# A change to a kernel

A Trainium2 kernel in raw Bass. Each change is traced through the code before it is run; then its result is given, and at the end why.

## The inputs

From the reference program:

~~~python
D_MODEL = 1024
BATCH = 1
SEQ = 256
DEPTH = 2
GRID_W = 64
CTX_LEN = 256
HEAD_DIM = 64
ROPE_THETA = 10000.0
NORM_EPS = 1e-6
Q_BLOCK = 128
NEG_INF = -1e30
ADA_CHUNKS = 6
NA_HEADS = 8
NA_WIN_H = 8
NA_WIN_W = 16
DIFF_HEADS = 4
DIFF_V_DIM = 2 * HEAD_DIM
GQA_Q_HEADS = 8
GQA_KV_HEADS = 2
GQA_GROUP = GQA_Q_HEADS // GQA_KV_HEADS
MLA_HEADS = 8
MLA_NOPE = 64
MLA_ROPE = 32
MLA_QK = MLA_NOPE + MLA_ROPE
MLA_V = 64
MLA_Q_RANK = 256
MLA_KV_RANK = 128
D_FF = 2816
N_EXPERTS = 8
TOP_K = 2
D_FF_EXPERT = 3584
MOE_BLOCK = 128
N_EVEN = (DEPTH + 1) // 2
N_ODD = DEPTH // 2
EVEN_COLS = (NA_HEADS * HEAD_DIM, NA_HEADS * HEAD_DIM, NA_HEADS * HEAD_DIM,
             DIFF_HEADS * 2 * HEAD_DIM, DIFF_HEADS * 2 * HEAD_DIM, DIFF_HEADS * DIFF_V_DIM)
ODD_COLS = (GQA_Q_HEADS * HEAD_DIM, GQA_KV_HEADS * HEAD_DIM, GQA_KV_HEADS * HEAD_DIM,
            MLA_Q_RANK, MLA_KV_RANK, MLA_ROPE)
EVEN_IN = sum(EVEN_COLS)
ODD_IN = sum(ODD_COLS)
~~~

The reference program's inputs, by name, type and shape:

~~~text
x: float32 [1, 256, 1024]
c: float32 [1, 1024]
ctx: float32 [1, 256, 1024]
c_ctx: float32 [1024]
ada_w: float32 [2, 1024, 6144]
ada_b: float32 [2, 6144]
norm1_g: float32 [2, 1024]
norm2_g: float32 [2, 1024]
ev_w_in: float32 [1, 1024, 3072]
ev_w_out: float32 [1, 1024, 1024]
na_q_g: float32 [1, 64]
na_k_g: float32 [1, 64]
na_rpb: float32 [1, 8, 15, 31]
diff_q_g: float32 [1, 64]
diff_k_g: float32 [1, 64]
diff_lq1: float32 [1, 64]
diff_lk1: float32 [1, 64]
diff_lq2: float32 [1, 64]
diff_lk2: float32 [1, 64]
diff_subln_g: float32 [1, 128]
ffn_w_gate: float32 [1, 1024, 2816]
ffn_w_up: float32 [1, 1024, 2816]
ffn_w_down: float32 [1, 2816, 1024]
od_w_in: float32 [1, 1024, 1184]
od_w_out: float32 [1, 1024, 1024]
gqa_q_g: float32 [1, 64]
gqa_k_g: float32 [1, 64]
mla_cq_g: float32 [1, 256]
mla_w_uq: float32 [1, 256, 768]
mla_ckv_g: float32 [1, 128]
mla_w_ukv: float32 [1, 128, 1024]
mla_q_g: float32 [1, 96]
mla_k_g: float32 [1, 96]
moe_router: float32 [1, 1024, 8]
moe_w1: float32 [1, 8, 1024, 3584]
moe_w3: float32 [1, 8, 1024, 3584]
moe_w2: float32 [1, 8, 3584, 1024]
~~~

## The kernel

This version passes the check below. Parts that the changes do not touch are left out, as marked.

~~~python
import math
from contextlib import ExitStack
import numpy as np
import concourse.bass as bass
from concourse import mybir
F32 = mybir.dt.float32
F32R = mybir.dt.float32r
I32 = mybir.dt.int32
ALU = mybir.AluOpType
ACT = mybir.ActivationFunctionType
AX = mybir.AxisListType
P = 128
# ... lines 13 to 24 left out
FT = D_FF // P
# ... lines 26 to 43 left out
NUF = 4 * (FT // 2) + 4 * 8
UF = 2
# ... lines 46 to 100 left out
def build_kernel(nc, a, out):
    with ExitStack() as ctx:
# ... lines 103 to 255 left out
        at = {nj: g for g, nj in enumerate(order)}
# ... lines 257 to 296 left out
        for nm in ("n00", "n01", "n10"):
            norm[nm] = {k: sem(f"{nm}_{k}") for k in ("square", "summed", "root", "scaled", "ready")}
# ... lines 299 to 302 left out
        proj = {}
        for nm in ("L0", "L1"):
            proj[nm] = {k: sem(f"proj{nm}_{k}") for k in
                        ("done", "squared", "reduced", "root", "taken", "rotated", "turned", "stored")
                        + (("keys_scaled", "rotary_ready") if nm == "L1" else ())}
        att = {}
        for nm in ("A0", "A1"):
            att[nm] = {k: sem(f"att{nm}_{k}") for k in
# ... lines 311 to 313 left out
        for nm in ("O0", "O1"):
            outp[nm] = {k: sem(f"out{nm}_{k}") for k in ("done", "added")}
# ... lines 316 to 321 left out
        f_used = sem("ffn_unit_used")
# ... lines 323 to 378 left out
        gate_at, up_at, down_at = {}, {}, {}
        for nm, js in (("F0", range(0, 6)), ("D0", range(0, 4)), ("F0", range(6, 11)), ("D0", range(4, 8))):
            for j in js:
                assert first_unit(nm, j) == len(unit_src)
                for q in range(2):
                    for z in range(2):
                        cs = slice(q * P, (q + 1) * P)
                        if nm == "F0":
                            w = slot3(at[nm, j], 256)[:, KT * z:KT * (z + 1), cs]
                            (gate_at, up_at)[z][len(unit_src)] = 2 * j + q
# ... lines 389 to 394 left out
        assert len(unit_src) == NUF
# ... lines 396 to 399 left out
        def unit_parts(u):
# ... lines 401 to 403 left out
            return tuple(b[u % UF][:, 0:n].rearrange("p (k n) -> p k n", n=P) for b in (uhi, ulo))
# ... lines 405 to 409 left out
        for n, nj in enumerate(dsum):
            released[at[nj]] = (acc_rd, n + 1)
        for j in range(6):
            released[at["W0", j]] = (proj["L0"]["done"], 4 * j + 4)
        released[at["A0a", 3]] = (proj["L0"]["done"], 24)
# ... lines 415 to 417 left out
        for j in range(11):
            released[at["F0", j]] = (f_lo, first_unit("F0", j) + 4)
        for j in range(8):
            released[at["D0", j]] = (f_lo, first_unit("D0", j) + 4)
        def head_unit(kind, g, t, lhs, w, width, bank, **kw):
            return dict(kind=kind, g=g, t=t, lhs=lhs, w=w, width=width, bank=bank, **kw)
        def v3(ap, b):
            return ap.rearrange("p (a b) -> p a b", b=b)
        def piece(g, i):
            return rslot(g)[:, i * FU:(i + 1) * FU]
        def piece_hi(c, i):
            if c % 2 == 1:
                return ring3r[:, i * FU:(i + 1) * FU]
            return fsa[:, i, :] if i < 3 else scr_hi[:, :]
        def piece_lo(c, i):
            return ring012r[:, slot_of(at["W0", c]), i * FU:(i + 1) * FU]
        def o_piece(h, i):
            return piece(at["O0", h], i)
        def o_piece_hi(h, i):
            return (o0wh if h else ring012r[:, slot_of(at["F0", 0]), :])[:, i * FU:(i + 1) * FU]
        def o_piece_lo(h, i):
            return ring012r[:, slot_of(at["O0", h]), i * FU:(i + 1) * FU]
        outl = hidh[:, 0:KT, :]
        units = {"L0": [], "L1": []}
        nv = 0
        for j in range(6):
            for t in range(4):
                u = len(units["L0"])
                g = at["W0", j]
                un = dict(g=g, t=t, chunk=j, width=512, bank=u % 4, last=(t == 3), copies=[], groups=[])
                if j in (2, 5):
                    c0 = 0 if j == 2 else 512
                    un["copies"] = [(V0[:, t, c0:c0 + 512], ps[u % 4][:, :])]
                else:
                    q = {0: 0, 1: 1, 3: 2, 4: 3}[j]
                    nm = ("na_q_g", "na_k_g", "diff_q_g", "diff_k_g")[q]
                    tb = tn[nv % 3]
                    un["sq"] = ps[u % 4][:, :]
                    un["groups"] = [dict(src=v3(ps[u % 4][:, :], HD), sq=(0, 512), nh=8, hd=HD, dst=v3(tb, HD),
                                         gain=vv(nm), outs=[v3(tb, HD)],
                                         rope=(rope_of(64, t) + (0, 64)) if (q >= 2 and t < 2) else None)]
                    un["turn"] = [tb[:, c * P:(c + 1) * P] for c in range(4)]
                    un["store"] = (QT0[q][:, :, t * P:(t + 1) * P], P)
                    nv += 1
# ... lines 462 to 471 stand in the diff
            tb = tn[v % 3]
            ts = slice(t * P, (t + 1) * P)
            un = dict(c=c, t=t, bank=b, copies=[], groups=[], needs=0)
            if c in (0, 1, 2):
                g = at["W1", c]
                width = (512, 512 if t < 2 else 256, 160)[c]
                wv = slot3(g, 512) if c < 2 else rslot(g)[:, 0:KT * 160].rearrange("p (a b) -> p a b", b=160)
                un.update(lhs=[hT[:, k, ts] for k in range(KT)], w=[wv[:, k, 0:width] for k in range(KT)])
            else:
                g = at["U1", 0]
            un["g"] = g
            if c == 0:
                un["groups"] = [dict(src=v3(ps[b][:, :], HD), sq=(0, 512), nh=8, hd=HD, dst=v3(tb, HD),
                                     gain=vv("gqa_q_g"), outs=[v3(tb, HD)], rope=rope_of(64, t) + (0, 64))]
                un["turn"] = [tb[:, i * P:(i + 1) * P] for i in range(4)]
                un["store"] = (QcT[:, :, ts], P)
            elif c == 1:
                kb = kn[:, v % 3, :]
                dup = tb[:, 0:256].rearrange("p (v c d) -> p c v d", c=2, d=HD)
                un["copies"] = [(Vc[:, t, :], ps[b][:, 128:256])]
                un["groups"] = [dict(src=v3(ps[b][:, 0:128], HD), sq=(0, 128), nh=2, hd=HD, dst=v3(kb, HD),
                                     gain=vv("gqa_k_g"), outs=[dup[:, 0], dup[:, 1]],
                                     rope=(rope_of(64, t) + (0, 64)) if t < 2 else None)]
                un["turn"] = [tb[:, 0:128], tb[:, 128:256]]
                un["store"] = (KcT[:, :, ts], P)
                if t < 2:
                    cq = tb[:, 256:512].unsqueeze(1)
                    un["groups"].append(dict(src=ps[b][:, 256:512].unsqueeze(1), sq=(256, 512), nh=1, hd=256,
                                             dst=cq, gain=vv("mla_cq_g"), outs=[cq], rope=None))
                    un["turn"] += [tb[:, 256:384], tb[:, 384:512]]
                    un["store2"] = (cqT[:, :, ts], 2)
            elif c == 2:
                ck = tb[:, 0:128].unsqueeze(1)
                un["copies"] = [(krt[:, t, :], ps[b][:, 128:160])]
                un["groups"] = [dict(src=ps[b][:, 0:128].unsqueeze(1), sq=(0, 128), nh=1, hd=128, dst=ck,
                                     gain=vv("mla_ckv_g"), outs=[ck], rope=None)]
                un["turn"] = [tb[:, 0:128]]
                un["store"] = (ckvT[:, ts].unsqueeze(1), P)
            elif c == "q":
                width = 384
                qb = tb[:, 0:384].rearrange("p (h d) -> p h d", d=MLA_QK)
                un.update(lhs=[cqT[:, k, ts] for k in range(2)], w=[uqw[:, k, hh * 384:(hh + 1) * 384] for k in range(2)],
                          needs=step_of[1, t, 0] + 1)
                un["groups"] = [dict(src=ps[b][:, 0:384].rearrange("p (h d) -> p h d", d=MLA_QK), sq=(0, 384), nh=4,
# ... lines 516 to 519 left out
            else:
# ... lines 521 to 523 left out
                un.update(lhs=[ckvT[:, ts]], w=[ukvw[:, hh * 512:(hh + 1) * 512]], needs=step_of[2, t, 0] + 1)
# ... lines 525 to 529 left out
            un["sq"] = pv[:, :, 0:64] if c == "kv" else ps[b][:, 0:width]
            if c == "kv":
# ... lines 532 to 536 left out
            units["L1"].append(un)
        for c in range(3):
            released[at["W1", c]] = (proj["L1"]["done"], 1 + max(x for x, q in enumerate(sequence) if q[0] == c))
        released[at["U1", 0]] = (proj["L1"]["done"], 1 + max(x for x, q in enumerate(sequence) if q[0] in ("q", "kv")))
        for us in units.values():
            v = 0
            for un in us:
                un["x"] = next(i for i, o in enumerate(us) if o is un)
# ... lines 545 to 548 left out
        N1 = len(units["L1"])
        LAGT = 2
        def att_plan(layer):
            diffs, heads = [], []
            tiles = range(4) if layer == 0 else range(2)
            for t in tiles:
# ... lines 555 to 557 left out
                for p in range(4):
# ... lines 559 to 572 left out
                    else:
                        kv = p // 2
                        diffs.append(dict(kind="head", t=t, nk=nk, col=p * P, last=(p == 3), half=0,
                                          q=[QcT[r, p, qs] for r in (lo, hi)], k=[KcT[r, kv, :] for r in (lo, hi)],
                                          bias=[None, None],
                                          v=[[Vc[:, kt, kv * 64:kv * 64 + 64] for kt in kts]] * 2))
# ... lines 579 to 584 left out
            if layer == 0:
                for t, where in enumerate((22, 25, 28, 31)):
# ... lines 587 to 618 left out
        def _(sp):
# ... lines 620 to 632 left out
            for g, (nm, j) in enumerate(order):
# ... lines 634 to 705 left out
        def _(pool):
# ... lines 707 to 710 left out
            def rotate(nm):
                s = proj[nm]
                for un in units[nm]:
                    if not un["groups"]:
                        continue
                    if un.get("c") == "kv":
                        continue
                    pool.wait_ge(s["taken"], un["x"] + 1)
                    for gr in un["groups"]:
                        nh, hd = gr["nh"], gr["hd"]
                        gb = gr["gain"].unsqueeze(1).to_broadcast([P, nh, hd])
                        if gr["rope"] is None:
                            for o in gr["outs"]:
                                ch.after(pool.tensor_tensor(o, gr["dst"], gb, ALU.mult))
                            continue
                        cos, sin, r0, rl = gr["rope"]
                        if un.get("c") != "q":
                            ch.after(pool.tensor_tensor(gr["dst"], gr["dst"], gb, ALU.mult))
                        q = rl // 4
                        x = gr["dst"][:, :, r0:r0 + rl]
                        va = ra[:, 0:nh * rl].rearrange("p (h d) -> p h d", d=rl)
                        vb = rb[:, 0:nh * rl].rearrange("p (h d) -> p h d", d=rl)
                        pool.tensor_tensor(va, x, cos.unsqueeze(1).to_broadcast([P, nh, rl]), ALU.mult)
                        x4 = x.rearrange("p h (a c q) -> p h a c q", a=2, c=2)
                        b4 = vb.rearrange("p h (a c q) -> p h a c q", a=2, c=2)
                        s4 = sin.rearrange("p (a c q) -> p a c q", a=2, c=2)
                        for c in range(2):
                            for ax in range(2):
                                ins = pool.tensor_tensor(b4[:, :, ax, c, :], x4[:, :, ax, 1 - c, :],
                                                         s4[:, ax, c, :].unsqueeze(1).to_broadcast([P, nh, q]), ALU.mult)
                        ch.after(ins)
                        for o in gr["outs"]:
                            ch.after(pool.tensor_tensor(o[:, :, r0:r0 + rl], va, vb, ALU.add))
                    pool.sem_inc(s["rotated"], 1)
                    if un.get("c") == 2:
                        t = un["t"]
                        kr = krt[:, t, :]
                        ins = pool.tensor_tensor(kr, kr, vv("mla_k_g")[:, MLA_NOPE:MLA_QK], ALU.mult)
                        if t < 2:
                            ch.after(ins)
                            cos, sin = rope_of(32, t)
                            va, vb = ra[:, 0:32], rb[:, 0:32]
                            pool.tensor_tensor(va, kr, cos, ALU.mult)
                            x4 = kr.rearrange("p (a c q) -> p a c q", a=2, c=2)
                            b4 = vb.rearrange("p (a c q) -> p a c q", a=2, c=2)
                            s4 = sin.rearrange("p (a c q) -> p a c q", a=2, c=2)
                            for c in range(2):
                                ins = pool.tensor_tensor(b4[:, :, c, :], x4[:, :, 1 - c, :], s4[:, :, c, :], ALU.mult)
# ... lines 759 to 765 stand in the diff
                    i = jb["pair"]
                    pool.wait_ge(s["inverse"], i + 1)
                    for e in range(2 if jb["kind"] == "head" else 1):
                        c = (2 * i + e) % 64
                        pr = prob[2 * (i % 3) + e][:, 0:jb["nk"]]
                        pool.tensor_scalar(pr, pr, rsum[:, c:c + 1], 1.0, ALU.mult, ALU.mult).then_inc(s["scaled"], 1)
            rotate("L0")
            rp = a["rpb"]
            pool.wait_ge(proj["L0"]["done"], 20)
            for rr in range(2):
                for h in range(8):
                    off = (h * RPB_DR + 1 - rr) * RPB_ROW + GRID_W - 1
                    pool.dma_start(bt[rr * 64:rr * 64 + 64, h, :, :],
                                   bass.AP(rp.tensor, off, [[2 * GRID_W - 2, 64], [RPB_ROW, 6], [1, 64]])).then_inc(s_bt, 16)
            att_pool("A0")
            pool.wait_ge(att["A0"]["turned"], plans["A0"]["banks"])
            pool.memset(zeros, 0.0).then_inc(z_set, 1)
            for f in range(FT):
                pool.wait_ge(f_hh, f + 1)
                if f == 10:
                    pool.wait_ge(s_zero, 128)
                pool.tensor_tensor(hidl[:, kept(f), :], hbuf[f % 2], hidh[:, kept(f), :].bitcast(F32), ALU.subtract)\
                    .then_inc(f_hl, 1)
            rotate("L1")
            att_pool("A1")
            for hh in range(2):
                pool.wait_ge(tok_sc, hh + 1)
                hs = htok[:, 1, hh * 512:(hh + 1) * 512]
                pool.tensor_tensor(hs, hs, shift_b[:, hh * 512:(hh + 1) * 512], ALU.add).then_inc(tok_rd, 1)
            pool.wait_ge(tok_rd, 4)
            pool.wait_ge(s_zero, 128)
            pool.wait_ge(idx_rd, 1)
            for t in range(2):
                for c in range(2):
                    pool.indirect_dma_start(xs, bass.IndirectOffsetOnAxis(ap=slot_i[:, c, t:t + 1], axis=0),
                                            htok[:, t, :], None).then_inc(xs_rd, 16)
            pool.wait_ge(items_rd, 1)
            last_n = pool.value_load(nit[0:1, 0:1], min_val=NE - 1, max_val=NE * ROUNDS - 1)
            pool.wait_ge(y_st, last_n * 16 + 16)
            pool.sem_inc(y_all, 1)
            pool.wait_ge(y_all, 1)
            pool.wait_ge(xs_rd, 64)
            pool.wait_ge(bidx_rd, 1)
            for t in range(2):
                for c in range(2):
# ... lines 811 to 817 left out
        def _(act):
# ... lines 819 to 830 left out
            def proj_act(nm, between=lambda x: None):
                s = proj[nm]
# ... lines 833 to 854 left out
                def store(un):
# ... lines 856 to 864 left out
                    ins.then_inc(s["stored"], 1)
                us = units[nm]
                for x in range(len(us) + (3 if nm == "L0" else 1)):
# ... lines 868 to 871 left out
                    if late and nm == "L1":
# ... lines 873 to 945 left out
            def weights_hi(c, i):
# ... lines 947 to 949 left out
                if c >= 2:
                    act.wait_ge(proj["L0"]["done"], 4 * (c - 2) + 4)
# ... lines 952 to 963 left out
                    act.wait_ge(ada_tr, RING + c)
                    act.activation(adar0, ps[6][:, :], ACT.Copy).then_inc(ada_row, 1)
                if x % 4 >= 2 and c < 5:
                    for i in (2 * (x % 4) - 4, 2 * (x % 4) - 3):
                        weights_hi(c + 1, i)
            proj_act("L0", between)
            def output_hi(h, i):
                if i == 0:
                    g = at["O0", h]
                    act.wait_ge(slot_full[slot_of(g)], 16 * loads_upto(g))
                act.activation(o_piece_hi(h, i), o_piece(h, i), ACT.Copy).then_inc(o_hi, 1)
            def between(i):
                if i in (4, 6, 8, 10):
                    output_hi(0, (i - 4) // 2)
            att_act("A0", between)
            for i in range(4):
                output_hi(1, i)
            def unit_high(u):
                g, w = unit_src[u]
                if u % 4 == 0:
                    act.wait_ge(slot_full[slot_of(g)], 16 * loads_upto(g))
                if u >= UF and u not in first_parts:
                    act.wait_ge(f_used, u - UF + 1)
                act.activation(unit_parts(u)[0], w, ACT.Copy).then_inc(f_hi, 1)
            for d in range(KT):
                if d == 5:
                    for u in range(3):
                        unit_high(u)
                if d == 6:
                    unit_high(3)
                    act.activation(rt8[:, 1, 0:1], eps[:, 0:1], ACT.Sqrt)
                act.wait_ge(outp["O0"]["added"], d + 1)
                for c in range(2):
                    tc = slice(c * S_LAT, (c + 1) * S_LAT)
                    ins = act.activation(xa0[:, d, tc], xT[:, d, tc], ACT.Copy, scale=amod[:, 0, 1, d, c:c + 1])
                ins.then_inc(n_xa, 1)
            act.wait_ge(norm["n01"]["summed"], 1)
            act.activation(rt8[:, 0, 0:4], ps[6][:, 0:4], ACT.Sqrt, bias=eps[:, 0:1], scale=1.0 / D)\
               .then_inc(norm["n01"]["root"], 1)
            for k in range(KT):
                act.wait_ge(norm["n01"]["scaled"], k + 1)
                for c in range(2):
                    tc = slice(c * S_LAT, (c + 1) * S_LAT)
                    act.activation(hTh[:, k, tc], hraw[:, k, tc], ACT.Identity, bias=ada[:, 0, 24 + k, c:c + 1])\
# ... lines 1008 to 1019 stand in the diff
                    for c in range(2):
                        tc = slice(c * S_LAT, (c + 1) * S_LAT)
                        ins = act.activation(xa0[:, n - KT, tc], xT[:, n - KT, tc], ACT.Copy,
                                             scale=amod[:, 1, 0, n - KT, c:c + 1])
                    ins.then_inc(n_xa, 1)
                    if n == 2 * KT - 2:
                        act.activation(rt8[:, 1, 0:1], eps[:, 0:1], ACT.Sqrt)
                if u - UF in gate_at:
                    f = gate_at[u - UF]
                    act.wait_ge(f_used, u - UF + 1)
                    if f >= 2:
                        act.wait_ge(mul_rd, 2 + f - 1)
                    act.activation(sq[f % 2], ps[2 * (f % 2)][:, :], ACT.Silu).then_inc(silu_rd, 1)
            act.wait_ge(norm["n10"]["summed"], 1)
            act.activation(rt8[:, 0, 0:4], ps[6][:, 0:4], ACT.Sqrt, bias=eps[:, 0:1], scale=1.0 / D)\
               .then_inc(norm["n10"]["root"], 1)
            for c in range(2):
                for k in range(KT):
                    act.wait_ge(norm["n10"]["scaled"], KT * c + k + 1)
                    hv = hT[:, k, c * S_LAT:(c + 1) * S_LAT]
                    act.activation(hv, hv, ACT.Identity, bias=ada[:, 1, k, c:c + 1]).then_inc(norm["n10"]["ready"], 1)
                if c == 0:
                    act.wait_ge(sb_mm, 1)
                    for hh in range(2):
                        act.activation(shift_b[:, hh * 512:(hh + 1) * 512], ps[2 + hh][:, :], ACT.Copy).then_inc(sb_rd, 1)
                    act.activation(ro[:, 7, 1, :], ps[6][:, NE:2 * NE], ACT.Copy).then_inc(sb_rd, 1)
            store = proj_act("L1")
            def between(i):
                if i < 2:
                    store(units["L1"][N1 - 2 + i])
            att_act("A1", between)
            def unit_hi(u, base):
                if u % 4 == 0:
                    c = u // 4
                    full = 112 * (u // NU) + 16 * ((c % MCH) // MRING + 1)
                    act.wait_ge(mslot_full[c % MRING], full if base is None else base * 112 + full)
                act.activation(whi[:, u % URING, :], mslot[(u // 4) % MRING][:, (u % 4) * UNIT:(u % 4 + 1) * UNIT],
                               ACT.Copy).then_inc(m_hi, 1)
            for d in range(KT):
                act.wait_ge(outp["O1"]["added"], d + 1)
                act.activation(xa[:, d, :], xT[:, d, 0:S_LAT], ACT.Copy, scale=amod[:, 1, 1, d, 0:1]).then_inc(xa_rd, 1)
                if d == 3:
                    act.wait_ge(outp["O1"]["done"], 4)
                for u in ((0, 1), (2, 3), (4, 5), (6,))[d - 3] if 3 <= d < 7 else ():
# ... lines 1064 to 1110 left out
        def _(dve):
# ... lines 1112 to 1154 left out
                ch.after(dve.scalar_tensor_tensor(out=amod[:, l, w, :, 0:nc_], in0=ada[:, l, 24 * w + 8:24 * w + 16, 0:nc_],
                                                  scalar=1.0, in1=ng[:, w, l, :].unsqueeze(2).to_broadcast([P, KT, nc_]),
                                                  op0=ALU.add, op1=ALU.mult))
            def norm_recip(nm, nt):
                dve.wait_ge(norm[nm]["root"], 1)
                ch.after(dve.reciprocal(rstd[:, 0:nt], rt[:, 0:nt]))
            def proj_dve(nm, between=lambda x: None):
                s, us = proj[nm], units[nm]
                def take(x, un):
                    if un["copies"]:
                        if un["groups"]:
                            dve.wait_ge(s["squared"], un["v"] + 1)
                        else:
                            dve.wait_ge(s["done"], x + 1)
                        for d, sr in un["copies"]:
                            ins = dve.tensor_copy(d, sr)
                        if not un["groups"]:
                            ins.then_inc(s["taken"], 1)
                def reduce(un):
                    if un["groups"]:
                        v = un["v"]
                        dve.wait_ge(s["squared"], v + 1)
                        if un.get("c") == 2:
                            dve.tensor_reduce(sskr[:, un["t"]:un["t"] + 1], sq[v % 2][:, 128:160], AX.X, ALU.add)
                        o = 0
                        for gr in un["groups"]:
                            lo, hi = gr["sq"]
                            ins = dve.tensor_reduce(ss[:, v % 4, o:o + gr["nh"]],
                                                    sq[v % 2][:, lo:hi].rearrange("p (h d) -> p h d", d=gr["hd"]),
                                                    AX.X, ALU.add)
                            o += gr["nh"]
                        ins.then_inc(s["reduced"], 1)
                        if un.get("c") == 2:
                            dve.wait_ge(s["reduced"], v + 1)
                            dve.tensor_scalar(krb[:, un["t"]:un["t"] + 1], sskr[:, un["t"]:un["t"] + 1], 1.0 / MLA_QK, EPS,
                                              ALU.mult, ALU.add)
                def second(un):
                    v = un["v"]
                    dve.wait_ge(s["root"], v + 1)
                    nh = sum(gr["nh"] for gr in un["groups"])
                    ch.after(dve.reciprocal(rs8[:, v % 4, 0:nh], rt8[:, v % 4, 0:nh]))
                    if v >= 3:
                        dve.wait_ge(s["turned"], v - 2)
                    if un.get("c") == "kv":
                        gr = un["groups"][0]
# ... lines 1200 to 1206 stand in the diff
                        return
                    o = 0
                    for gr in un["groups"]:
                        ins = dve.tensor_tensor(gr["dst"], gr["src"],
                                                rs8[:, v % 4, o:o + gr["nh"]].unsqueeze(2)
                                                .to_broadcast([P, gr["nh"], gr["hd"]]), ALU.mult)
                        o += gr["nh"]
                        if un.get("c") == "q":
                            ch.after(ins)
                            ins = dve.tensor_tensor(gr["dst"], gr["dst"],
                                                    gr["gain"].unsqueeze(1).to_broadcast([P, gr["nh"], gr["hd"]]), ALU.mult)
                    ins.then_inc(s["taken"], 1)
                pend = None
                for x, un in enumerate(us):
                    if pend is not None:
                        second(pend)
                        pend = None
                    if nm == "L0":
                        take(x, un)
                    reduce(un)
                    if nm == "L1":
                        take(x, un)
                    if un["groups"]:
                        pend = un
                    between(x)
                if pend is not None:
                    second(pend)
            def output_low(h, i):
                dve.wait_ge(o_hi, 4 * h + i + 1)
                dve.tensor_tensor(o_piece_lo(h, i), o_piece(h, i), o_piece_hi(h, i).bitcast(F32), ALU.subtract)\
                   .then_inc(o_lo, 1)
            def att_dve(nm):
                s, pl = att[nm], plans[nm]
                for i in range(NSTEP[nm] + 1):
                    jb = job_at(pl, i)
                    if is_pair(jb):
                        n = jb["pair"]
                        for e in range(2):
                            c = (2 * n + e) % 64
                            bank = ps[jb["sbank"] + e]
                            dve.wait_ge(s["score"], 2 * n + e + 1)
                            if jb["bias"][e] is not None:
                                b3 = bank[:, 0:S_LAT].rearrange("p (r c) -> p r c", c=GRID_W)
                                ch.after(dve.tensor_tensor(b3, b3, jb["bias"][e], ALU.add))
                            dve.tensor_reduce(nmx[:, c:c + 1], bank[:, 0:jb["nk"]], AX.X, ALU.max, negate=True)\
# ... lines 1252 to 1395 left out
                    dve.wait_ge(take_rd, 13)
                    mod(1, 0)
                for k in (2 * (v % 4), 2 * (v % 4) + 1):
                    for z in range(conds(n)):
                        acc_step(n, k, z)
            dve.sem_inc(mul_rd, 2)
            for i in range(4):
                output_low(1, i)
            s, o = norm["n01"], outp["O0"]
            for d in range(KT):
                dve.wait_ge(o["done"], d + 1)
                for c in range(2):
                    tc = slice(c * S_LAT, (c + 1) * S_LAT)
                    ins = dve.scalar_tensor_tensor(out=xT[:, d, tc], in0=ps[d % 4][:, tc], scalar=ada[:, 0, 16 + d, c:c + 1],
                                                   in1=xT[:, d, tc], op0=ALU.mult, op1=ALU.add)
                ins.then_inc(o["added"], 1)
                dve.wait_ge(o["added"], d + 1)
                x = xT[:, d, :]
                if d == KT - 1:
                    dve.tensor_tensor(sq[1], x, x, ALU.mult).then_inc(s["square"], 1)
                    break
                ch.after(dve.tensor_tensor(sq[min(d, 1)], x, x, ALU.mult))
                if d == KT - 2:
                    dve.tensor_tensor(sq[0], sq[0], sq[1], ALU.add).then_inc(s["square"], 1)
                    dve.wait_ge(s["square"], 1)
                elif d:
                    ch.after(dve.tensor_tensor(sq[0], sq[0], sq[1], ALU.add))
                if d == 3:
                    modulate(0)
                for u in {4: (0,), 5: (1, 2), 6: (3,)}.get(d, ()):
                    unit_low(u)
            dve.wait_ge(s["root"], 1)
            dve.reciprocal(rs8[:, 0, 0:4], rt8[:, 0, 0:4]).then_inc(n_inv, 1)
            dve.wait_ge(n_rows, 1)
            for k in range(KT + 1):
                if k < KT:
                    dve.wait_ge(n_xa, k + 1)
                    dve.tensor_tensor(hraw[:, k, :], xa0[:, k, :], ps[7][:, :], ALU.mult).then_inc(s["scaled"], 1)
                for c in range(2 if k else 0):
                    tc = slice(c * S_LAT, (c + 1) * S_LAT)
                    dve.wait_ge(s["ready"], 2 * (k - 1) + c + 1)
                    dve.scalar_tensor_tensor(out=hTl[:, k - 1, tc], in0=hraw[:, k - 1, tc],
                                             scalar=ada[:, 0, 24 + k - 1, c:c + 1], in1=hTh[:, k - 1, tc].bitcast(F32),
                                             op0=ALU.add, op1=ALU.subtract).then_inc(n01_low, 1)
            unit_low(4)
# ... lines 1441 to 1450 stand in the diff
                if u - UF - 1 in down_at:
                    n = down_at[u - UF - 1]
                    d = n % KT
                    dve.wait_ge(f_used, u - UF)
                    for c in range(2):
                        tc = slice(c * S_LAT, (c + 1) * S_LAT)
                        ins = dve.scalar_tensor_tensor(out=xT[:, d, tc], in0=ps[4 + n % 2][:, tc],
                                                       scalar=ada[:, 0, 40 + d, c:c + 1], in1=xT[:, d, tc],
                                                       op0=ALU.mult, op1=ALU.add)
                    ins.then_inc(dn_add, 1)
                    if n >= KT:
                        dve.wait_ge(dn_add, n + 1)
                        x = xT[:, d, :]
                        s = norm["n10"]["square"]
                        if d == KT - 1:
                            dve.tensor_tensor(sq[1], x, x, ALU.mult).then_inc(s, 1)
                        else:
                            ch.after(dve.tensor_tensor(sq[min(d, 1)], x, x, ALU.mult))
                        if d == KT - 2:
                            dve.tensor_tensor(sq[0], sq[0], sq[1], ALU.add).then_inc(s, 1)
                            dve.wait_ge(s, 1)
                        elif 0 < d < KT - 1:
                            ch.after(dve.tensor_tensor(sq[0], sq[0], sq[1], ALU.add))
                if 5 <= u < NUF:
                    unit_low(u)
                if u >= 4:
                    modulate(u - 1)
            s = norm["n10"]
            dve.wait_ge(s["root"], 1)
            dve.reciprocal(rs8[:, 0, 0:4], rt8[:, 0, 0:4]).then_inc(n_inv, 1)
            dve.wait_ge(n_rows, 2)
            for c in range(2):
                tc = slice(c * S_LAT, (c + 1) * S_LAT)
                for k in range(KT):
                    dve.wait_ge(n_xa, KT + k + 1)
                    dve.tensor_tensor(hT[:, k, tc], xa0[:, k, tc], ps[7][:, tc], ALU.mult).then_inc(s["scaled"], 1)
            proj_dve("L1")
            att_dve("A1")
            def unit_lo(u, base):
                dve.wait_ge(m_hi, u + 1 if base is None else base * NU + (u + 1))
                dve.tensor_tensor(wlo[:, u % URING, :], mslot[(u // 4) % MRING][:, (u % 4) * UNIT:(u % 4 + 1) * UNIT],
                                  whi[:, u % URING, :].bitcast(F32), ALU.subtract).then_inc(m_lo, 1)
            for d in range(KT):
                dve.wait_ge(outp["O1"]["done"], d + 1)
                dve.scalar_tensor_tensor(out=xT[:, d, 0:S_LAT], in0=ps[d % 2][:, 0:S_LAT], scalar=ada[:, 1, 16 + d, 0:1],
# ... lines 1496 to 1628 left out
        def _(pe):
# ... lines 1630 to 1682 left out
            def proj_pe(nm, between=lambda x: None):
                s, us = proj[nm], units[nm]
                def turn(un):
                    v = un["v"]
                    if un.get("c") == "kv":
# ... lines 1688 to 1690 left out
                    if v >= 2:
                        pe.wait_ge(s["stored"], v - 1)
                    for c, src in enumerate(un["turn"]):
# ... lines 1694 to 1696 left out
                for x in range(len(us) + (LAGT if nm == "L0" else 0)):
                    if x < len(us):
# ... lines 1699 to 1716 left out
                        if nm == "L1":
# ... lines 1718 to 1725 left out
                            elif un["needs"]:
                                pe.wait_ge(s["stored"], un["needs"])
                            else:
                                pe.wait_ge(norm["n10"]["ready"], KT if un["t"] < 2 else 2 * KT)
                        if nm == "L1" and x >= 2:
# ... lines 1731 to 1839 left out
            pe.wait_ge(proj["L0"]["stored"], NV["L0"])
            pe.wait_ge(proj["L0"]["taken"], len(units["L0"]))
# ... lines 1842 to 1866 left out
            def gate_first():
                pe.wait_ge(f_lo, 4)
                for k in range(KT):
                    pe.wait_ge(n01_low, 2 * k + 2)
                    for u in range(4):
# ... lines 1872 to 1874 left out
                        if k == KT - 1:
                            ins.then_inc(f_used, 1)
            def gate_up(c, nq, i=None):
                for q in range(2):
                    f = 2 * c + q
                    pe.wait_ge(mul_rd, f + 1 if i is None else i * 4 + (f + 1))
                    for z in range(2):
# ... lines 1882 to 1887 left out
                        ins.then_inc(f_used, 1)
                    if q == 0:
                        ada_sum(c - 1 if c < 6 else c + 1, nq, i)
            def down(half):
                f0, nf = half * HALF_T[0], HALF_T[half]
                for j in range(4 * half, 4 * half + 4):
                    for q in range(2):
                        n = 2 * j + q
                        if n >= 2:
                            pe.wait_ge(dn_add, n - 1)
                        for z in range(2):
                            u = first_unit("D0", j) + 2 * q + z
                            pe.wait_ge(f_lo, u + 1)
                            pe.wait_ge(f_hl, f0 + (z + 1) * nf // 2)
                            wh, wl = unit_parts(u)
                            for k in range(nf // 2):
                                fk = z * nf // 2 + k
                                ins = split3(ps[4 + n % 2][:, :], wh[:, k, :], wl[:, k, :], hidh[:, fk, :],
                                             hidl[:, fk, :], fk == 0, fk == nf - 1)
                            ins.then_inc(f_used, 1)
                        if q == 0 and j in (0, 4):
                            ada_sum(12 if j else 5, 1 if j else 2)
                    if j in (1, 5):
                        ada_sum(6 if j == 1 else 13, 1)
            gate_first()
            gate_up(1, 2)
            with pe.Fori(0, 2) as i:
                for j in range(2):
                    gate_up(2 + j, 2, i)
            down(0)
            with pe.Fori(0, 2) as i:
                for j in range(2):
                    gate_up(6 + j, 1, i)
            gate_up(10, 1)
            down(1)
            pe.wait_ge(take_rd, 20)
            for k in range(KT):
                row = ada[:, 1, 24 + k, 0:1].to_broadcast([P, P])
                pe.matmul(ps[2 + k // 4][:, (k % 4) * P:(k % 4 + 1) * P], row, ident, start=True, stop=True)
                ins = pe.matmul(ps[6][:, NE:2 * NE], row, rtr[:, k, :], start=(k == 0), stop=(k == KT - 1))
            ins.then_inc(sb_mm, 1)
            norm_pe("n10", 2)
            def between(x):
                if x == 1:
                    pe.wait_ge(sb_rd, 3)
# ... lines 1933 to 1939 stand in the diff
                elif i == LAG_TURN:
                    pe.wait_ge(proj["L1"]["stored"], N1)
            def between(i):
                if i < 2:
                    turn(units["L1"][N1 - 2 + i])
            att_pe("A1", ahead, between)
            def router_tile(d):
                pe.wait_ge(xa_rd, d + 1)
                for t in range(2):
                    ts = slice(t * P, (t + 1) * P)
                    pe.transpose(ps[2 + 2 * t + d // 4][:, (d % 4) * P:(d % 4 + 1) * P], xa[:, d, ts], ident)
                    ins = pe.matmul(ps[6][:, t * NE:(t + 1) * NE], xa[:, d, ts], rtr[:, d, :], start=(d == t == 0), stop=False)
                if d == KT - 1:
                    pe.wait_ge(xs_sq, 1)
                    for t in range(2):
                        ins = pe.matmul(ps[6][:, 2 * NE + t:2 * NE + t + 1], sq[0][:, t * P:(t + 1) * P], ones[:, 0:1],
                                        start=False, stop=(t == 1))
                    ins.then_inc(tok_t, 1)
            def between(d):
                if d >= 1:
                    router_tile(d - 1)
            out_pe("O1", "A1", S_LAT, 2, between)
            router_tile(KT - 1)
            pe.wait_ge(rt_sel, 1)
            up = cv("upper")
            ch0, ch1 = ro[:, 5, 0, :], ro[:, 5, 1, :]
            pe.matmul(ps[7][:, 0:NE], up, ch0, start=True, stop=True)
            pe.matmul(ps[7][:, NE:2 * NE], ones[:, :], ch0, start=True, stop=False)
            pe.matmul(ps[7][:, NE:2 * NE], up, ch1, start=False, stop=True)
            pe.matmul(ps[7][:, 2 * NE:3 * NE], ones[:, :], ch0, start=True, stop=False)
            pe.matmul(ps[7][:, 2 * NE:3 * NE], ones[:, :], ch1, start=False, stop=True).then_inc(rt_pos, 1)
            def gather_first():
                pe.wait_ge(m_sel, 1)
                pe.wait_ge(tok_rd, 4)
                for hh in range(2):
                    for q in range(4):
                        d = 4 * hh + q
                        for t in range(2):
                            ins = pe.matmul(ps[4 + hh][:, q * CAP:(q + 1) * CAP], htok[:, t, d * P:(d + 1) * P],
                                            sel[:, t, :], start=(t == 0), stop=(t == 1))
                    ins.then_inc(m_gat, 1)
            def turn_tokens(n):
                pe.wait_ge(x_full, n * 16 + 16)
                for hh in range(2):
                    for q in range(4):
# ... lines 1985 to 2059 left out
def kernel(**inputs):
# ... lines 2061 to 2070 left out
    arrays = {
# ... lines 2072 to 2075 left out
        "vec": np.concatenate([x[n].reshape(-1) for n, _ in VEC]),
# ... lines 2077 to 2092 left out
~~~

## The check

Each version is built for the chip and then run in the instruction-level simulator with its race detector on. The run must end, and the outputs must be finite and agree with the reference within bounds. A version can fail by a data race, a semaphore race, a deadlock, NaN or inf, wrong values, a read of memory that it has not written, or a refusal by the build. The simulator fills memory that was never written with NaN and refuses most reads of bytes that still belong to an earlier tile.

## Change 1, to the kernel above

~~~diff
--- before.py
+++ after.py
@@ -462,10 +462,11 @@
                 units["L0"].append(un)
         uqw = rslot(at["U1", 0])[:, 0:1536].rearrange("p (k n) -> p k n", k=2)
         ukvw = rslot(at["U1", 0])[:, 1536:2560]
-        sequence = [(2, 0, 0), (2, 1, 0), (1, 0, 0), (0, 0, 0), (1, 1, 0), (0, 1, 0), ("q", 0, 0), (2, 2, 0),
-                    ("kv", 0, 0), ("q", 0, 1), (2, 3, 0), ("kv", 0, 1), ("q", 1, 0), (1, 2, 0), ("kv", 1, 0), ("q", 1, 1),
-                    (1, 3, 0), ("kv", 1, 1), ("kv", 2, 0), ("kv", 2, 1), ("kv", 3, 0), ("kv", 3, 1)]
+        sequence = [(2, 0, 0), (0, 1, 0), (1, 0, 0), (0, 0, 0), (1, 1, 0), (2, 2, 0), (2, 1, 0), ("kv", 0, 0),
+                    (2, 3, 0), ("kv", 0, 1), ("q", 0, 0), ("q", 1, 1), (1, 3, 0), ("kv", 2, 0), ("kv", 3, 1), ("q", 0, 1),
+                    ("q", 1, 0), (1, 2, 0), ("kv", 2, 1), ("kv", 1, 1), ("kv", 1, 0), ("kv", 3, 0)]
         step_of = {ct: x for x, ct in enumerate(sequence)}
+        rotary_of = {t: n + 1 for n, t in enumerate(t for c, t, _ in sequence if c == 2)}
         nkv = nrot = 0
         for v, (c, t, hh) in enumerate(sequence):
             b = v % 4
@@ -759,7 +760,7 @@
                             ch.after(ins)
                             ins = pool.tensor_tensor(kr, va, vb, ALU.add)
                         ins.then_inc(s["rotary_ready"], 1)
-                        pool.wait_ge(s["rotary_ready"], t + 1)
+                        pool.wait_ge(s["rotary_ready"], rotary_of[t])
             def att_pool(nm):
                 s, pl = att[nm], plans[nm]
                 for jb in pl["pairs"]:
@@ -1008,12 +1009,12 @@
                        .then_inc(norm["n01"]["ready"], 1)
             unit_high(4)
             for u in range(UF, NUF + UF + 1):
-                if u - UF - 1 in up_at:
-                    f = up_at[u - UF - 1]
+                if 5 <= u < NUF:
+                    unit_high(u)
+                if u - UF in up_at:
+                    f = up_at[u - UF]
                     act.wait_ge(mul_rd, 2 + f + 1)
                     act.activation(hidh[:, kept(f), :], hbuf[f % 2], ACT.Copy).then_inc(f_hh, 1)
-                if 5 <= u < NUF:
-                    unit_high(u)
                 if down_at.get(u - UF - 1, 0) >= KT:
                     n = down_at[u - UF - 1]
                     act.wait_ge(dn_add, n + 1)
@@ -1200,7 +1201,7 @@
                         by_head = rs8[:, v % 4, 0:4].unsqueeze(2)
                         dve.tensor_tensor(gr["dst"][:, :, 0:MLA_NOPE], gr["src"], by_head.to_broadcast([P, 4, MLA_NOPE]),
                                           ALU.mult).then_inc(s["taken"], 1)
-                        dve.wait_ge(s["rotary_ready"], un["t"] + 1)
+                        dve.wait_ge(s["rotary_ready"], rotary_of[un["t"]])
                         dve.tensor_tensor(gr["dst"][:, :, MLA_NOPE:MLA_QK],
                                           krt[:, un["t"], :].unsqueeze(1).to_broadcast([P, 4, MLA_ROPE]),
                                           by_head.to_broadcast([P, 4, MLA_ROPE]), ALU.mult).then_inc(s["keys_scaled"], 1)
@@ -1441,10 +1442,10 @@
             modulate(1)
             modulate(2)
             for u in range(UF, NUF + UF + 1):
-                if u - UF - 1 in up_at:
-                    f = up_at[u - UF - 1]
+                if u - UF in up_at:
+                    f = up_at[u - UF]
                     dve.wait_ge(silu_rd, f + 1)
-                    dve.wait_ge(f_used, u - UF)
+                    dve.wait_ge(f_used, u - UF + 1)
                     if f >= 2:
                         dve.wait_ge(f_hl, f - 1)
                     dve.tensor_tensor(hbuf[f % 2], sq[f % 2], ps[2 * (f % 2) + 1][:, :], ALU.mult).then_inc(mul_rd, 1)
@@ -1933,7 +1934,7 @@
             turn = proj_pe("L1", between)
             def ahead(i):
                 if i == 0:
-                    pe.wait_ge(proj["L1"]["stored"], step_of[1, 3, 0] + 1)
+                    pe.wait_ge(proj["L1"]["stored"], 1 + max(x for x, q in enumerate(sequence) if q[0] in (0, 1)))
                     pe.wait_ge(proj["L1"]["taken"], N1 - 2)
                 elif i == 1:
                     pe.wait_ge(proj["L1"]["taken"], N1)
~~~

### Trace

1. The hunks, in order.
- Hunk 1: a new order for the 22 entries of `sequence`, plus a new dict `rotary_of`. It moves banks `b = v % 4`, `tn[v % 3]`, `kn[:, v % 3]`, `needs`, and the `released` counts of W1.
- Hunk 2 (Pool): the wait on `rotary_ready` becomes `rotary_of[t]`.
- Hunk 3 (ACT, FFN): `unit_high(u)` now precedes the `hidh` copy, and the copy serves up unit u-2 instead of u-3.
- Hunk 4 (DVE): the kv wait becomes `rotary_of[un["t"]]`.
- Hunk 5 (DVE, FFN): the `hbuf` product serves up unit u-2, with `f_used` at u-UF+1.
- Hunk 6 (PE): the first attention wait on `stored` is computed from classes 0 and 1.

2. The new order by step: 0 (2,0), 1 (0,1), 2 (1,0), 3 (0,0), 4 (1,1), 5 (2,2), 6 (2,1), 7 kv00, 8 (2,3), 9 kv01, 10 q00, 11 q11, 12 (1,3), 13 kv20, 14 kv31, 15 q01, 16 q10, 17 (1,2), 18 kv21, 19 kv11, 20 kv10, 21 kv30. That is 22 entries: four of class 2, four of class 1, two of class 0, four q and eight kv. The multiset is that of the old list, so no tile or half is lost.

3. Does a projection read `cqT` or `ckvT` before its store? PE has `pe.wait_ge(s["stored"], un["needs"])`. The values are: q00 waits 3, q11 waits 5, kv00 waits 1, kv20 waits 6, kv31 waits 9, kv1x waits 7. Each equals the producer's step plus one, so data are ordered. Could the wait hang? PE keeps two turns for attention (`turn(units["L1"][N1 - 2 + i])`), so turns lag about two steps, and ACT stores lag about three (23 trips, with 20 and 21 left for attention). A gap above three steps is therefore safe. The gaps are 7 for kv00, 8 for q00, 7 for q11, 8 for kv20, 6 for kv31 and 12 or more for kv1x. The smallest is 6, so no cycle.

4. `rotary_of` enumerates the t of class 2 in order: 0, 2, 1, 3. It becomes {0: 1, 2: 2, 1: 3, 3: 4}. Pool walks `units["L1"]` in the same order and issues one `ins.then_inc(s["rotary_ready"], 1)` per class-2 unit, followed by a wait on that exact count. For t=2 the value reached is 2; the old t+1 would be 3 and would block there. The new value matches.
DVE then: kv00 waits 1, kv20 waits 2, kv31 waits 4, kv11 and kv10 wait 3. Pool reaches these after `taken` 1, 6, 9 and 7, all earlier than the kv units at 7, 13, 14, 19. DVE issues `second` of those producers long before. No hang, and `krt[:, t, :]` is final when read.

5. Adjacent class-2 units at 5 and 6: do `sskr`, `krb` or `ra`/`rb` collide? `sskr` and `krb` are indexed by t, and `sq[v % 2]` alternates. Unit 5 has t=2 and uses no rope scratch. Unit 6 writes `va` after Pool's chained add of unit 4 and after the `rotary_ready` wait of unit 5. The Trainium skill warns that consecutive Pool instructions do not order the Q7 cores, but these operands stay in their own partitions, and the dependent pairs pass `ch.after` or a wait. Clean.

6. Rotating buffers: DVE writes `tb` only after `dve.wait_ge(s["turned"], v - 2)`, meaning units 0 to v-3 are turned. The wait counts by v, not class, so `tn` and `kn` reuse holds for any order. Banks go by `v % 4`; `ps[2]` and `ps[3]` were read by ACT for `shift_b`, and PE waits `sb_rd` 3 at x==1, before unit 2.

7. `hT` readiness: unit 5 now has t=2 and needs `2 * KT`, two steps sooner than before. ACT gives all 16 `ready` increments before `proj_act("L1")`, DVE gives all `scaled` before `proj_dve("L1")`, and the `sb_mm` ACT waits for precedes `proj_pe`. No cycle. Unit 1 (0,1) needs only KT: the half c=0 covers 256 columns, so t=1 is included.

8. Weight slots: `released` uses maxima over `sequence`: W1 0 at 4, W1 1 at 18, W1 2 at 9, U1 at 22. Each is the last use plus one. U1 is first read at step 7 instead of 6. Whether PE's `slot_full` wait depends on a particular tile being first of its class lies in left-out lines 1699 to 1725; nothing printed contradicts it.

9. Attention start: job 0 waits `stored` 18, since (1,2) is at step 17. The old expression would give step 12 plus one, 13, which by itself does not cover `KcT` of t=2, though PE's turn of unit 19 has already waited `stored` 18. Stores 0 to 19 precede attention, so 18 is reachable. `taken` 20 leaves units 20 and 21, both kv, on banks 0 and 1, as the old tail did. Later jobs wait `taken` N1 and, at LAG_TURN, `stored` N1. The unprinted job order decides when MLA is first read; before LAG_TURN the old tail also left kv units unstored.

10. FFN first trips. Units 0 to 3 are gate0, up0, gate1, up1. At u=2 ACT does silu f=0. At u=3 DVE waits `silu_rd` 1 and `f_used` 2, multiplies, and `mul_rd` becomes 3; ACT waits 2+0+1=3. At u=5 ACT does `unit_high(5)` first (`f_used` 4), then waits `mul_rd` 4; DVE does product f=1, then `unit_low(5)`. Had ACT waited on the product first, it would still not block DVE, whose product precedes its `f_hi` wait. No cycle.
The count is right: unit u-2 used means `f_used` at least u-1, which is u-UF+1. DVE therefore reads `ps[2 * (f % 2) + 1]` after PE finished it, and PE's next write there waits `mul_rd` f+1, the product of f-2.

11. Buffer reuse: `hbuf[f % 2]` is overwritten after `f_hl` f-1, which covers Pool's reading of f-2, itself after `f_hh`. `sq[f % 2]` is rewritten by silu after `mul_rd` 2+f-1, the product of f-2. Both are counts of f, unaffected by the shift.

12. Middle trip, the turn to down: f=11 is up unit 23, now served at u=25. DVE there multiplies after `f_used` 24, then does `unit_low(25)`. PE unit 25 needs `f_hl` 12 and `f_lo` 26; ACT has already done `unit_high(25)` (`f_used` 24), then the copy, then Pool follows. It progresses. For f=12 (up unit 41, u=43), DVE waits `f_used` 42, so units 24 to 39 have finished reading `hidh` and `hidl` before any overwrite through `kept(f)`.

13. Last trips: f=21 is up unit 59, served at u=61, before `unit_low(61)`; PE unit 61 then needs `f_hl` 22, met. `range(UF, NUF + UF + 1)` runs to 78, so down units up to 75 at u-3 are still covered. DVE first writes `sq` for the norm in the second half's down steps, after the last product.

14. Earlier waits in DVE's loop: could the product at u block `modulate`? `unit_low(u)` already needed `f_hi` u+1, which ACT gives after `f_used` u-1, the same count. At u=3 and 5 the same units are complete from `gate_first`. No new dependency arises.

15. Forecast: no printed line yields a fault. The riskiest new access is the kv read of `krt` out of t order, closed by `dve.wait_ge(s["rotary_ready"], rotary_of[un["t"]])`; next is `KcT` at attention start, closed by the new maximum. The remaining doubt is the left-out PE and ACT lines that might depend on the old order. A pass is expected.

Verdict before the run: it passes the check (chance of passing: 80 in 100).

### Result

The version passed the check. It also gave the right result on a Trainium2 chip.

## Why change 1 passed

A near version deadlocked:

~~~text
DeadlockException: Deadlock detected!
simulate(): machine quiescent with 7 timeline(s) still parked — deadlock:
  Core 0: PL waits for an instruction of its own.
  The program has branches, so an instruction said to be still to come may never run.
  Core 0: PL is stuck at I-843 (EventSemaphore, just before kernel.py:724): projL1_rotary_ready (Sem169) is 2 and must be >= 3. PL I-853 (TensorTensor, kernel.py:760) would add 1, but comes 7 instructions after this wait, on the same engine; 1 more instruction would add to it.
[cut]
~~~

From that version to this one:

~~~diff
--- before.py
+++ after.py
@@ -467,4 +467,5 @@
                     ("q", 1, 0), (1, 2, 0), ("kv", 2, 1), ("kv", 1, 1), ("kv", 1, 0), ("kv", 3, 0)]
         step_of = {ct: x for x, ct in enumerate(sequence)}
+        rotary_of = {t: n + 1 for n, t in enumerate(t for c, t, _ in sequence if c == 2)}
         nkv = nrot = 0
         for v, (c, t, hh) in enumerate(sequence):
@@ -760,5 +761,5 @@
                             ins = pool.tensor_tensor(kr, va, vb, ALU.add)
                         ins.then_inc(s["rotary_ready"], 1)
-                        pool.wait_ge(s["rotary_ready"], t + 1)
+                        pool.wait_ge(s["rotary_ready"], rotary_of[t])
             def att_pool(nm):
                 s, pl = att[nm], plans[nm]
@@ -1201,5 +1202,5 @@
                         dve.tensor_tensor(gr["dst"][:, :, 0:MLA_NOPE], gr["src"], by_head.to_broadcast([P, 4, MLA_NOPE]),
                                           ALU.mult).then_inc(s["taken"], 1)
-                        dve.wait_ge(s["rotary_ready"], un["t"] + 1)
+                        dve.wait_ge(s["rotary_ready"], rotary_of[un["t"]])
                         dve.tensor_tensor(gr["dst"][:, :, MLA_NOPE:MLA_QK],
                                           krt[:, un["t"], :].unsqueeze(1).to_broadcast([P, 4, MLA_ROPE]),
~~~

The place where the new order could most easily break is the count of `rotary_ready`. Class-2 units now come as t = 0, 2, 1, 3, and Pool raises the semaphore once for each in that order. Pool then waits at once on a count: with `t + 1`, the second class-2 unit (t = 2) would wait for 3 while only two increments have been issued.

The near version's message shows exactly that: `projL1_rotary_ready` "is 2 and must be >= 3", and the instruction that would add one "comes 7 instructions after this wait, on the same engine". That later instruction is the increment of the next class-2 unit, t = 1, which Pool cannot reach past its own wait.

`rotary_of` gives {0: 1, 2: 2, 1: 3, 3: 4}, the position of each t in issue order, so `pool.wait_ge(s["rotary_ready"], rotary_of[t])` asks for 2 there and is met. The DVE wait uses the same map. With `t + 1` it would ask 2 for t = 1, whose `krt` tile is final only at 3; but DVE would already have waited for 4 at kv31, an earlier step, so the break is in Pool's wait.

The rule, from the code and the message: a counting semaphore tells how many increments came, so a wait that is to cover a producer must name at least the producer's place in the order, and a count that can be reached before it, not its tile index.

The trace in hindsight. The forecast was right. Step 4 decided it: it recounted `rotary_of` and said that the old t+1 "would be 3 and would block there", which the near version's message confirms.

The gaps of step 3 hold when recounted: kv00 at step 7 needs the store of step 0 (gap 7), q00 at step 10 that of step 2 (8), q11 at 11 that of step 4 (7), kv20 at 13 that of step 5 (8), kv31 at 14 that of step 8 (6), and kv11 and kv10 at 19 and 20 that of step 6 (13 and 14), so "12 or more for kv1x" is true and the smallest gap is 6.

Steps 8 and 9 rested on left-out PE lines and job order; the pass settles both for this order in the simulator.

To carry over. When a change reorders the units that raise a counting semaphore, recompute every wait on it, on the producer's own engine and on consumers, from the new issue order; a count taken from the tile index holds only while tiles come in ascending order.
